# A change to a kernel

A Trainium2 kernel in Tile. Each change is traced through the code before it is run; then its result is given, and at the end why.

## The inputs

From the reference program:

~~~python
D_MODEL = 1024
BATCH = 1
SEQ = 512
DEPTH = 2
N_A_LAYERS = DEPTH // 2
N_B_LAYERS = DEPTH - N_A_LAYERS
SSM_EXPAND = 2
SSM_D_INNER = SSM_EXPAND * D_MODEL
SSM_HEAD_DIM = 64
SSM_HEADS = SSM_D_INNER // SSM_HEAD_DIM
SSM_GROUPS = 4
SSM_HEADS_PER_GROUP = SSM_HEADS // SSM_GROUPS
SSM_STATE = 128
SSM_CONV = 4
SSM_CHUNK = 128
SSM_CONV_DIM = SSM_D_INNER + 2 * SSM_GROUPS * SSM_STATE
SSM_IN_DIM = 2 * SSM_D_INNER + 2 * SSM_GROUPS * SSM_STATE + SSM_HEADS
SB_HEADS = 16
SB_HEAD_DIM = 64
SB_WIDTH = SB_HEADS * SB_HEAD_DIM
SB_BLOCK = 128
D_FF = 2816
FFN_CONV = 3
PLE_DIM = 256
NORM_EPS = 1e-6
SSM_NORM_EPS = 1e-5
kernel_name = "yoco_mamba2_stickbreak_hybrid"
~~~

The reference program's inputs, by name, type and shape:

~~~text
x: float32 [1, 512, 1024]
p: float32 [2, 1, 512, 256]
attn_norm: float32 [2, 1024]
ffn_norm: float32 [2, 1024]
ple_norm: float32 [2, 1024]
ssm_in_proj: float32 [1, 1024, 5152]
ssm_conv_w: float32 [1, 4, 3072]
ssm_conv_b: float32 [1, 3072]
ssm_dt_bias: float32 [1, 32]
ssm_a_log: float32 [1, 32]
ssm_d: float32 [1, 32]
ssm_norm: float32 [1, 2048]
ssm_out_proj: float32 [1, 2048, 1024]
kv_norm: float32 [1024]
w_kv: float32 [1024, 2048]
w_q: float32 [1, 1024, 1024]
w_o: float32 [1, 1024, 1024]
ffn_up: float32 [2, 1024, 5632]
ffn_conv_w: float32 [2, 3, 5632]
ffn_conv_b: float32 [2, 5632]
ffn_down: float32 [2, 2816, 1024]
ple_gate: float32 [2, 1024, 1024]
ple_proj: float32 [2, 256, 1024]
final_norm: float32 [1024]
~~~

## The kernel

This version passes the check below. Parts that the changes do not touch are left out, as marked.

~~~python
from contextlib import ExitStack
import numpy as np
import concourse.bass as bass
import concourse.tile as tile
from concourse import mybir
from concourse._compat import with_exitstack
F32 = mybir.dt.float32
F32R = mybir.dt.float32r
AF = mybir.ActivationFunctionType
ALU = mybir.AluOpType
P = 128
T = 512
NCH = 4
KD = 8
NG = 4
NHEAD = 32
MASKED = -(2.0 ** 100)
def _plan():
    def full(name, kt, ms):
        return [(name, k, m) for m in ms for k in range(kt)]
    o = full("dt", 8, [0]) + full("in", 8, list(range(32, 40)) + [16, 17, 18, 19, 20])
    for q in range(11):
        o += full("in", 8, [q, 21 + q])
    o += full("in", 8, range(11, 16))
    o += [("out", k, m) for m in range(3) for k in range(8)]
    o += [("out", k, m) for m in range(3) for k in range(8, 12)] + full("out", 12, [3])
    o += [("out", k, m) for m in range(4) for k in range(12, 16)]
    o += full("out", 16, range(4, 8))
    for i in "01":
        o += full("up" + i, 8, [f for j in range(22) for f in (j, 22 + j)])
        o += full("dn" + i, 22, range(8))
        o += full("pp" + i, 2, range(8))
        o += full("pg" + i, 8, range(8))
        if i == "0":
            o += full("q", 8, [0]) + full("k", 8, [0]) + full("v", 8, [0])
            o += full("q", 8, [1])
            for p in range(8):
                if p < 7:
                    o += full("k", 8, [p + 1]) + full("v", 8, [p + 1])
                if p < 6:
                    o += full("q", 8, [p + 2])
            o += [("o", k, m) for m in range(3) for k in range(6)]
            o += [("o", k, m) for m in range(3) for k in (6, 7)]
            o += full("o", 8, range(3, 8))
    assert len(o) % 16 == 8
    return o
PLAN = _plan()
NUNIT = len(PLAN) // 8
PRM = {}
_o = 0
# ... lines 51 to 55 left out
    PRM[_n] = (_o, _o + _w)
    _o += _w
NPRM = _o
class Weights:
    def __init__(self, nc, pool, src, ahead=2):
        self.nc, self.pool, self.src, self.ahead = nc, pool, src, ahead
        self.units, self.made, self.pos, self.gains, self.lo = {}, 0, 0, {}, {}
    def make(self, u, between=None):
        nc = self.nc
        raw = self.pool.tile([P, 8, P], F32, tag="raw", name="raw", bufs=3)
        cuts = 2 if u < 2 else 1
        parts = [slice(c * 8 // cuts, (c + 1) * 8 // cuts) for c in range(cuts)]
        for c, part in enumerate(parts):
            nc.sync.dma_start(
                out=raw[:, part].rearrange("p k m -> p (k m)"),
                in_=self.src[u][:, c * KD * P // cuts:(c + 1) * KD * P // cuts],
            )
            if between:
                between()
        name = PLAN[8 * u][0]
        if name in self.gains:
            nc.gpsimd.tensor_tensor(
                out=raw, in0=raw, in1=self.gains[name].unsqueeze(2).to_broadcast([P, 8, P]), op=ALU.mult
            )
        hi = self.pool.tile([P, 8, P], F32R, tag="whi", name="whi", bufs=3)
        lo = self.pool.tile([P, 8, P], F32R, tag="wlo", name="wlo", bufs=3)
        e = nc.gpsimd if self.lo.get(name) == "g" and u > 2 else nc.vector
        for part in parts:
            nc.scalar.copy(out=hi[:, part], in_=raw[:, part])
            e.tensor_tensor(out=lo[:, part], in0=raw[:, part], in1=hi[:, part].bitcast(F32), op=ALU.subtract)
        self.units[u] = (hi, lo)
    def next(self, what):
        assert PLAN[self.pos] == what, (PLAN[self.pos], what)
        u, i = divmod(self.pos, 8)
        while self.made < min(NUNIT, u + 1 + self.ahead):
            self.make(self.made)
            self.made += 1
        self.pos += 1
        hi, lo = self.units[u]
        return hi[:, i], lo[:, i]
@with_exitstack
def tile_yoco(ctx: ExitStack, tc: tile.TileContext, xT, pT, prm, cst, csb, wts, out, dbg=None):
    nc = tc.nc
    V, G, A, PE = nc.vector, nc.gpsimd, nc.scalar, nc.tensor
    const = ctx.enter_context(tc.tile_pool(name="const", bufs=1))
    wp = ctx.enter_context(tc.tile_pool(name="wp", bufs=3))
    sb = ctx.enter_context(tc.tile_pool(name="sb", bufs=1))
    ps = ctx.enter_context(tc.tile_pool(name="ps", bufs=1, space=bass.MemoryType.PSUM))
    ctx.enter_context(tc.manual_schedule(engines={mybir.EngineType.PE}))
    def H(dt=F32, shape=(P, T), name="h"):
        return sb.tile(list(shape), dt, tag="H", name=name, bufs=46)
    def S(tag, bufs, dt=F32, name=None):
        return sb.tile([P, T], dt, tag=tag, name=name or tag, bufs=bufs)
    def acc_bank(name="acc"):
        return ps.tile([P, T], F32, tag="acc", name=name, bufs=3)
    def aux_bank(name="aux"):
        return ps.tile([P, T], F32, tag="aux", name=name, bufs=5)
    ga = const.tile([P, KD], F32, name="ga")
    A.dma_start(out=ga, in_=prm[:, PRM["an0"][0]:PRM["an0"][1]])
    xt, xl = [], iter(range(KD))
    def load_x():
        for _ in range(KD // 2):
            x_k = sb.tile([P, T], F32, tag="X", name="x_k", bufs=8)
            nc.sync.dma_start(out=x_k, in_=xT[:, next(xl)])
            xt.append(x_k)
    wt = Weights(nc, wp, wts)
    wt.make(0, load_x)
    wt.made = 1
    pm = const.tile([P, NPRM], F32, name="pm")
    ct = const.tile([P, 416], F32, name="ct")
    ident, tri, ones, id2 = ct[:, 0:128], ct[:, 128:256], ct[:, 256:384], ct[:, 384:416]
    onesr = const.tile([P, P], F32R, name="onesr")
    mhalf = const.tile([P, 4], F32, name="mhalf")
    G.memset(mhalf, -0.5)
    def par(n):
        return pm[:, PRM[n][0]:PRM[n][1]]
    def split(src, gain=None, hi_eng="a", lo_eng="v"):
        hi, lo = H(F32R, name="hi"), H(F32R, name="lo")
        if gain is None:
            (A.copy if hi_eng == "a" else V.tensor_copy)(out=hi, in_=src)
            (V if lo_eng == "v" else G).tensor_tensor(out=lo, in0=src, in1=hi.bitcast(F32), op=ALU.subtract)
        else:
            A.activation(out=hi, in_=src, func=AF.Identity, scale=gain)
            V.scalar_tensor_tensor(
                out=lo, in0=src, scalar=gain, in1=hi.bitcast(F32), op0=ALU.mult, op1=ALU.subtract
            )
        return hi, lo
    def product(acc, name, m, ks, rhs, start=True, stop=True, hooks=None):
        ks = list(ks)
        for n, k in enumerate(ks):
            if hooks and n in hooks:
                hooks[n]()
            wh, wl = wt.next((name, k, m))
            xh, xl = rhs[k]
            PE.matmul(acc, lhsT=wl, rhs=xh, start=start and n == 0, stop=False)
            PE.matmul(acc, lhsT=wh, rhs=xl, start=False, stop=False)
            PE.matmul(acc, lhsT=wh, rhs=xh, start=False, stop=stop and n == len(ks) - 1)
    class Norm:
        def __init__(self, n, eps, kt, late=False):
            self.n, self.eps, self.kt, self.k, self.r = n, eps, kt, 0, None
            self.late = late
        def add(self, src):
            last = self.k == self.kt - 1
            if self.k == 0:
                self.acc = S("acc_sq", 1)
                A.activation(out=self.acc, in_=src, func=AF.Square)
            else:
                self.sq = S("sq", 2)
                A.activation(out=self.sq, in_=src, func=AF.Square)
                if not (last and self.late):
                    G.tensor_tensor(out=self.acc, in0=self.acc, in1=self.sq, op=ALU.add)
            self.k += 1
        def sums(self):
            pt = aux_bank("nsum")
            parts = [self.acc, self.sq] if self.late else [self.acc]
            for c in range(NCH):
                for n, a in enumerate(parts):
                    PE.matmul(
                        pt[:, c:c + 1], lhsT=a[:, c * P:(c + 1) * P], rhs=ones[:, 0:1],
                        start=n == 0, stop=n == len(parts) - 1,
                    )
            ms = const.tile([P, NCH], F32, tag="ms", name="ms", bufs=2)
            V.tensor_scalar(
                out=ms, in0=pt[:, 0:NCH], scalar1=1.0 / self.n, scalar2=self.eps, op0=ALU.mult, op1=ALU.add
            )
            G.tensor_tensor(out=ms, in0=ms, in1=mhalf, op=ALU.pow)
            self.dg = S("dg", 2, F32R), S("dg", 2, F32R)
            hi, lo = self.dg
            for c in range(NCH):
                cs = slice(c * P, (c + 1) * P)
                V.tensor_scalar(out=hi[:, cs], in0=ident, scalar1=ms[:, c:c + 1], scalar2=None, op0=ALU.mult)
                V.scalar_tensor_tensor(
                    out=lo[:, cs], in0=ident, scalar=ms[:, c:c + 1], in1=hi[:, cs].bitcast(F32),
                    op0=ALU.mult, op1=ALU.subtract,
                )
        def spread(self, copy=True):
            pr = aux_bank("nspr")
            for n, a in enumerate(self.dg):
                PE.matmul(pr, lhsT=onesr, rhs=a, start=n == 0, stop=n == 1)
            self.r = pr
            if copy:
                self.r = S("r", 2)
                A.copy(out=self.r, in_=pr)
    def residual(k, acc, norm, gain):
        V.tensor_tensor(out=xt[k], in0=acc, in1=xt[k], op=ALU.add)
        r = split(xt[k], gain)
        norm.add(xt[k])
        return r
    n0 = Norm(1024, 1e-6, KD)
    xg = []
    for k in range(KD):
        xg.append(split(xt[k], ga[:, k:k + 1]))
    dt_ps = aux_bank()
    product(dt_ps, "dt", 0, range(KD), xg)
    for k in range(KD):
        n0.add(xt[k])
    nc.sync.dma_start(out=ct, in_=cst)
    nc.sync.dma_start(out=pm, in_=prm)
    A.copy(out=onesr, in_=ones)
    for a in (par("scw"), par("scb")):
        V.tensor_scalar(out=a, in0=a, scalar1=0.5, scalar2=None, op0=ALU.mult)
    for i in "01":
        cw = par("fcw" + i).rearrange("p (j two k) -> p j two k", two=2, k=3)[:, :, 0]
        cb = par("fcb" + i).rearrange("p (j two) -> p j two", two=2)[:, :, 0]
        V.tensor_scalar(out=cw, in0=cw, scalar1=0.5, scalar2=None, op0=ALU.mult)
        V.tensor_scalar(out=cb, in0=cb, scalar1=0.5, scalar2=None, op0=ALU.mult)
    def conv(acc, r, w, b, taps, f):
        t = S("t", 2)
        V.tensor_tensor(out=t, in0=acc, in1=r, op=ALU.mult)
# ... lines 225 to 228 left out
        for s in range(1, taps):
            i = f * taps + taps - 1 - s
            V.scalar_tensor_tensor(
                out=c[:, s:], in0=t[:, :T - s], scalar=w[:, i:i + 1], in1=c[:, s:], op0=ALU.mult, op1=ALU.add
            )
        return c
    def xbc_ps(f, hooks=None):
        acc = acc_bank()
        product(acc, "in", 16 + f, range(KD), xg, hooks=hooks)
        return acc
    def xbc(f, acc=None):
        acc = acc or xbc_ps(f)
        c = conv(acc, n0.r, par("scw"), par("scb"), 4, f)
        th = S("th", 1)
        A.activation(out=th, in_=c, func=AF.Tanh)
        o = H(name="xbc") if f < 16 else sb.tile([P, T], F32, tag="X", name="bc", bufs=8)
        V.scalar_tensor_tensor(out=o, in0=th, scalar=1.0, in1=c, op0=ALU.add, op1=ALU.mult)
        return o
    b0 = xbc_ps(16)
    b1 = xbc_ps(17, hooks={0: n0.sums})
    b2 = xbc_ps(18, hooks={0: n0.spread})
    dtr = S("t", 2, name="dtr")
    V.tensor_tensor(out=dtr[0:NHEAD], in0=dt_ps[0:NHEAD], in1=n0.r[0:NHEAD], op=ALU.mult)
    bT = [xbc(16, b0), xbc(17, b1), xbc(18, b2)]
    tok = H(shape=(P, 4, P), name="tok")
    dt, acs, dst, esum = (tok[:, i] for i in range(4))
    tmp = S("d", 4, name="tmp").rearrange("p (i m) -> p i m", m=P)
    xd, u, sx, q_ = (tmp[:, i] for i in range(4))
    tm2 = S("d", 4, name="tm2").rearrange("p (i m) -> p i m", m=P)
    s2, mx, ea, adt = (tm2[:, i] for i in range(4))
    def dt_part1():
        pt = aux_bank()
        for c in range(NCH):
            PE.transpose(
                out=pt[:, c * 32:(c + 1) * 32], in_=dtr[0:NHEAD, c * P:(c + 1) * P], identity=ident[0:32, 0:32]
            )
        V.tensor_tensor(
            out=xd.rearrange("p (c h) -> p c h", c=NCH), in0=pt[:, 0:P].rearrange("p (c h) -> p c h", c=NCH),
            in1=par("dtb").unsqueeze(1).to_broadcast([P, NCH, NHEAD]), op=ALU.add,
        )
        V.tensor_scalar(out=mx, in0=xd, scalar1=0.0, scalar2=None, op0=ALU.max)
        V.scalar_tensor_tensor(out=u, in0=mx, scalar=-2.0, in1=xd, op0=ALU.mult, op1=ALU.add)
        A.activation(out=u, in_=u, func=AF.Exp)
        V.tensor_scalar(out=sx, in0=u, scalar1=2.0, scalar2=None, op0=ALU.add)
        V.reciprocal(out=sx, in_=sx)
        V.tensor_tensor(out=sx, in0=sx, in1=u, op=ALU.mult)
        V.tensor_tensor(out=s2, in0=sx, in1=sx, op=ALU.mult)
        V.tensor_scalar(out=q_, in0=s2, scalar1=1.0 / 15, scalar2=None, op0=ALU.mult)
        for k in (13, 11, 9, 7, 5, 3):
            V.scalar_tensor_tensor(out=q_, in0=q_, scalar=1.0 / k, in1=s2, op0=ALU.add, op1=ALU.mult)
        V.scalar_tensor_tensor(out=q_, in0=q_, scalar=1.0, in1=sx, op0=ALU.add, op1=ALU.mult)
        V.scalar_tensor_tensor(out=dt, in0=q_, scalar=2.0, in1=mx, op0=ALU.mult, op1=ALU.add)
        A.activation(out=ea[:, 0:NHEAD], in_=par("alog"), func=AF.Exp)
        V.scalar_tensor_tensor(
            out=adt.rearrange("p (c h) -> p c h", c=NCH), in0=dt.rearrange("p (c h) -> p c h", c=NCH), scalar=-1.0,
            in1=ea[:, 0:NHEAD].unsqueeze(1).to_broadcast([P, NCH, NHEAD]), op0=ALU.mult, op1=ALU.mult,
        )
    def dt_part2():
        pa = aux_bank()
        PE.matmul(pa[:, 0:P], lhsT=tri, rhs=adt, start=True, stop=True)
        PE.matmul(pa[:, P:2 * P], lhsT=ones, rhs=adt, start=True, stop=True)
        V.tensor_copy(out=acs, in_=pa[:, 0:P])
        V.tensor_tensor(out=dst, in0=pa[:, P:2 * P], in1=acs, op=ALU.subtract)
        A.activation(out=dst, in_=dst, func=AF.Exp)
        A.activation(out=esum, in_=pa[:, P:2 * P], func=AF.Exp)
    rows = H(F32R, name="rows")
    id2r = const.tile([P, 32], F32R, name="id2r")
    def dt_part3():
        pr = aux_bank()
        for c in range(NCH):
            PE.transpose(out=pr[0:NHEAD, c * P:(c + 1) * P], in_=acs[:, c * 32:(c + 1) * 32], identity=ident)
        G.memset(rows.bitcast(F32), 0.0)
        V.tensor_copy(out=rows[0:32], in_=pr[0:32])
        V.tensor_tensor(out=rows[32:64], in0=pr[0:32], in1=rows[0:32].bitcast(F32), op=ALU.subtract)
        A.copy(out=id2r, in_=id2)
    bT.append(xbc(19, xbc_ps(19, hooks={0: dt_part1})))
    cT = [xbc(20), xbc(21), xbc(22, xbc_ps(22, hooks={6: dt_part2})), xbc(23, xbc_ps(23, hooks={4: dt_part3}))]
    def heads(a, g):
        return lambda c: a[:, c * 32 + g * 8:c * 32 + g * 8 + 8].unsqueeze(2).to_broadcast([P, 8, 64])
    def v8(a):
        return a.rearrange("p (h d) -> p h d", h=8)
    xs = {}
    GRP, SEL, PAIR = {}, {}, {}
    def grp_a(g):
        pcb = aux_bank("pcb")
        for c in range(NCH):
            cs = slice(c * P, (c + 1) * P)
            PE.matmul(pcb[:, cs], lhsT=bT[g][:, cs], rhs=cT[g][:, cs], start=True, stop=True)
        cb = H(name="cb")
        V.tensor_tensor(
            out=cb.rearrange("p (c l) -> p c l", c=NCH), in0=pcb.rearrange("p (c l) -> p c l", c=NCH),
            in1=tri.unsqueeze(1).to_broadcast([P, NCH, P]), op=ALU.mult,
        )
        pb = aux_bank("pb")
        for c in range(NCH - 1):
            PE.transpose(out=pb[:, c * P:(c + 1) * P], in_=bT[g][:, c * P:(c + 1) * P], identity=ident)
        btok = H(name="btok")
        A.copy(out=btok[:, 0:3 * P], in_=pb[:, 0:3 * P])
        GRP[g] = dict(cb=cb, btok=btok, xr=[], xrd=[], prev=[None])
    def grp_x(g, c):
        px = aux_bank("px")
        for j in range(4):
            PE.transpose(out=px[:, j * P:(j + 1) * P], in_=xs[4 * g + j][:, c * P:(c + 1) * P], identity=ident)
        x_c = H(name="xr")
        V.tensor_tensor(out=v8(x_c), in0=v8(px), in1=heads(dt, g)(c), op=ALU.mult)
        GRP[g]["xr"].append(x_c)
        if c < NCH - 1:
            xd_c = H(name="xrd")
            G.tensor_tensor(out=v8(xd_c), in0=v8(x_c), in1=heads(dst, g)(c), op=ALU.mult)
            GRP[g]["xrd"].append(xd_c)
    def grp_s(g, c):
        G_ = GRP[g]
        pst = aux_bank("pst")
        PE.matmul(pst, lhsT=G_["btok"][:, c * P:(c + 1) * P], rhs=G_["xrd"][c], start=True, stop=True)
        st = H(name="st")
        if c == 0:
            A.copy(out=st, in_=pst)
        else:
            G.tensor_tensor(out=v8(st), in0=v8(G_["prev"][c]), in1=heads(esum, g)(c), op=ALU.mult)
            V.tensor_tensor(out=st, in0=pst, in1=st, op=ALU.add)
        G_["prev"].append(st)
    def select(q):
        SEL[q // 2] = H(F32R, shape=(P, 4, P), name="sel")
        A.copy(
            out=SEL[q // 2], in_=id2r[:, 2 * q:2 * q + 4].bitcast(F32).unsqueeze(2).to_broadcast([P, 4, P])
        )
    def pair_a(q):
        g, j = divmod(q, 4)
        sel = SEL[q // 2][:, 2 * (q % 2):2 * (q % 2) + 2]
        cb = GRP[g]["cb"]
        mts = []
        for i in range(2):
            h = 2 * q + i
            pb = aux_bank("pbc")
            PE.matmul(pb, lhsT=sel[:, i], rhs=rows, start=True, stop=True)
            d = S("d", 4)
            for c in range(NCH):
                cs = slice(c * P, (c + 1) * P)
                A.activation(
                    out=d[:, cs], in_=pb[:, cs], func=AF.Relu, scale=-1.0, bias=acs[:, c * 32 + h:c * 32 + h + 1]
                )
            A.activation(out=d, in_=d, func=AF.Exp, scale=-1.0)
            (G if i else V).tensor_tensor(out=d, in0=d, in1=cb, op=ALU.mult)
            mts.append(d)
        pe = aux_bank("pe")
        PE.matmul(pe[:, P:], lhsT=sel.rearrange("p i m -> p (i m)")[:, 64:192], rhs=rows[:, P:], start=True, stop=True)
        e = S("e", 2)
        A.activation(out=e[:, P:], in_=pe[:, P:], func=AF.Exp)
        PAIR[q] = (mts, e)
    def pair_b(q, sz):
        g, j = divmod(q, 4)
        mts, e = PAIR.pop(q)
        xr, prev = GRP[g]["xr"], GRP[g]["prev"]
        py = aux_bank("py")
        for c in range(NCH):
            for i in range(2):
                PE.matmul(
                    py[i * 64:(i + 1) * 64, c * P:(c + 1) * P], lhsT=xr[c][:, (2 * j + i) * 64:(2 * j + i + 1) * 64],
                    rhs=mts[i][:, c * P:(c + 1) * P], start=True, stop=True,
                )
        po = aux_bank("po")
        for c in range(1, NCH):
            cs = slice(c * P, (c + 1) * P)
            PE.matmul(po[:, cs], lhsT=prev[c][:, j * P:(j + 1) * P], rhs=cT[g][:, cs], start=True, stop=True)
        V.tensor_tensor(out=e[:, P:], in0=po[:, P:], in1=e[:, P:], op=ALU.mult)
        y = H(name="y")
        V.scalar_tensor_tensor(
            out=y, in0=xs[q], scalar=par("dsk")[:, q:q + 1], in1=py, op0=ALU.mult, op1=ALU.add
        )
        G.tensor_tensor(out=y[:, P:], in0=y[:, P:], in1=e[:, P:], op=ALU.add)
        V.scalar_tensor_tensor(out=y, in0=sz, scalar=0.5, in1=y, op0=ALU.mult, op1=ALU.mult)
        return y
    def z_tile(q, hooks=None):
        acc = acc_bank()
        product(acc, "in", q, range(KD), xg, hooks=hooks)
        t = S("t", 2)
        V.tensor_tensor(out=t, in0=acc, in1=n0.r, op=ALU.mult)
        th = S("th", 1)
        A.activation(out=th, in_=t, func=AF.Tanh, scale=0.5)
        o = H(name="sz")
        V.scalar_tensor_tensor(out=o, in0=th, scalar=1.0, in1=t, op0=ALU.add, op1=ALU.mult)
        return o
    gn = [None] * 16
    gts, gnorm = {}, {}
    def grp_norm(g):
        for j in range(4):
            f = 4 * g + j
            V.scalar_tensor_tensor(
                out=gts[f], in0=gts[f], scalar=par("snw")[:, f:f + 1], in1=gnorm[g].r, op0=ALU.mult, op1=ALU.mult
            )
            if dbg:
                dbg("g", f, gts[f])
            if g == 3:
                gn[f] = split(gts[f])
    for j in range(4):
        xs[j] = xbc(j)
        if j == 1:
            select(0)
        if j == 2:
            grp_a(0)
    pair_a(0)
    xs[4] = xbc(4)
    for c in range(NCH):
        grp_x(0, c)
    szs = {}
    accs = []
    nrm = Norm(1024, 1e-6, KD)
    for q in range(16):
        g, j = divmod(q, 4)
        if j == 0:
            gnorm[g] = Norm(512, 1e-5, 4)
        if q % 2 == 0 and q < 14:
            select(q + 2)
        hk = {4: gnorm[g - 1].spread} if j == 1 and g else None
        if q < 11:
            szs[q] = z_tile(q, hooks=hk)
        elif q < 13:
            szs[2 * q - 11] = z_tile(2 * q - 11)
        elif q == 13:
            szs[15] = z_tile(15, hooks=hk)
        else:
            accs.append(acc_bank())
            product(accs[-1], "out", q - 13, range(8), gn, stop=False)
        if hk:
            grp_norm(g - 1)
        if j == 0:
            grp_s(g, 0)
            grp_s(g, 1)
        if j == 3 and g < 3:
            grp_x(g + 1, 0)
            grp_x(g + 1, 1)
        if q < 15:
            pair_a(q + 1)
        if j == 0:
            grp_s(g, 2)
        if j == 1 and g < 3:
            grp_a(g + 1)
        if q < 11:
            xs[q + 5] = xbc(q + 5)
        elif q < 13:
            szs[2 * q - 10] = z_tile(2 * q - 10)
        if j == 3 and g < 3:
            grp_x(g + 1, 2)
            grp_x(g + 1, 3)
        if j == 0 and g:
            gnorm[g - 1].sums()
        gts[q] = pair_b(q, szs.pop(q))
        gnorm[g].add(gts[q])
        if q == 13:
            for f in range(8):
                gn[f] = split(gts[f])
            accs.append(acc_bank())
            product(accs[-1], "out", 0, range(8), gn, stop=False)
        if q == 14:
            for f in range(8, 12):
                gn[f] = split(gts[f])
    for k in range(KD):
        xt[k] = sb.tile([P, T], F32, tag="X", name="x_k", bufs=8)
        nc.sync.dma_start(out=xt[k], in_=xT[:, k])
    product(accs[0], "out", 0, range(8, 12), gn, start=False, stop=False)
    product(accs[1], "out", 1, range(8, 12), gn, start=False, stop=False, hooks={2: gnorm[3].sums})
    product(accs[2], "out", 2, range(8, 12), gn, start=False, stop=False)
    accs.append(aux_bank("acc3"))
    product(accs[3], "out", 3, range(12), gn, stop=False, hooks={2: gnorm[3].spread})
    grp_norm(3)
    xg = []
    def res_out(m, acc):
        xg.append(residual(m, acc, nrm, par("fn0")[:, m:m + 1]))
        if dbg:
            dbg("x1", m, xt[m])
    for m in range(4):
        product(accs[m], "out", m, range(12, 16), gn, start=False)
        res_out(m, accs[m])
    for m in range(4, KD):
        acc = acc_bank()
        product(acc, "out", m, range(16), gn)
        res_out(m, acc)
    def layer_tail(i, xg, nrm, nrm_next, next_split):
        h, cs, wait = [], [], []
        def glu(acc, f):
            cs.append(conv(acc, nrm.r, par(f"fcw{i}"), par(f"fcb{i}"), 3, f))
            if f % 2:
                c0, c1 = cs[-2:]
                th = S("th", 1)
                A.activation(out=th, in_=c0, func=AF.Tanh)
                V.scalar_tensor_tensor(out=th, in0=th, scalar=1.0, in1=c0, op0=ALU.add, op1=ALU.mult)
                hf = S("d", 4, name="hf")
                G.tensor_tensor(out=hf, in0=th, in1=c1, op=ALU.mult)
                h.append(split(hf))
        for f in range(44):
            acc = acc_bank()
            m = f // 2 + 22 * (f % 2)
            product(acc, f"up{i}", m, range(KD), xg, hooks={0: {6: nrm.sums}, 1: {5: nrm.spread}}.get(f))
            wait.append((acc, f))
            if f >= 1:
                for a_ in wait:
                    glu(*a_)
                wait = []
        nrm = Norm(1024, 1e-6, KD)
# ... lines 528 to 536 left out
        for m in range(KD):
            acc = acc_bank()
            product(acc, f"dn{i}", m, range(22), h)
            xg.append(residual(m, acc, nrm, par(f"pn{i}")[:, m:m + 1]))
            if dbg:
                dbg(f"xf{i}", m, xt[m])
        pp = []
        for m in range(KD):
            acc = acc_bank()
            product(acc, f"pp{i}", m, range(2), pk)
            pp_m = H(name="pp")
            A.copy(out=pp_m, in_=acc)
            pp.append(pp_m)
        nrm.sums()
        res = []
        for m in range(KD):
            acc = acc_bank()
            product(acc, f"pg{i}", m, range(KD), xg, hooks={4: nrm.spread} if m == 0 else None)
            t = S("t", 2)
            V.tensor_tensor(out=t, in0=acc, in1=nrm.r, op=ALU.mult)
            A.activation(out=t, in_=t, func=AF.Tanh, scale=0.5)
            V.scalar_tensor_tensor(out=t, in0=t, scalar=1.0, in1=pp[m], op0=ALU.add, op1=ALU.mult)
            V.scalar_tensor_tensor(out=xt[m], in0=t, scalar=0.5, in1=xt[m], op0=ALU.mult, op1=ALU.add)
            if next_split:
                res.append(split(xt[m]))
            nrm_next.add(xt[m])
            if not next_split:
                res.append(H(name="xo"))
                A.activation(out=res[m], in_=xt[m], func=AF.Identity, scale=par("fin")[:, m:m + 1])
            if dbg:
                dbg(f"xp{i}", m, xt[m])
        return res
    n_kv = Norm(1024, 1e-6, KD)
    wt.gains = {"q": par("an1"), "k": par("kvn"), "v": par("kvn")}
    xg = layer_tail(0, xg, nrm, n_kv, True)
    cbt = S("d", 4, name="cbt")
    nc.sync.dma_start(out=cbt, in_=csb)
    cr = H(F32R, name="cr")
    A.copy(out=cr, in_=cbt)
    ntri, nones, mask = cr[:, 0:128], cr[:, 128:256], cr[:, 256:512]
    identr = const.tile([P, P], F32R, name="identr")
    A.copy(out=identr, in_=ident)
    LO = [slice(0, 64), slice(64, 128)]
    qs, ks, vs = {}, {}, {}
    def proj(name, m, hooks=None):
        acc = acc_bank()
        product(acc, name, m, range(KD), xg, hooks=hooks)
        return acc
    def q_split(p, acc):
        t = S("t", 2)
        V.scalar_tensor_tensor(out=t, in0=acc, scalar=0.125, in1=n_kv.r, op0=ALU.mult, op1=ALU.mult)
        qs[p] = []
        for i in range(2):
            me, ot = LO[i], LO[1 - i]
            qh, ql = H(F32R, name="qh"), H(F32R, name="ql")
            V.tensor_copy(out=qh[me], in_=t[me])
            V.tensor_copy(out=qh[ot], in_=t[me])
            V.tensor_tensor(out=ql[me], in0=t[me], in1=qh[me].bitcast(F32), op=ALU.subtract)
            V.tensor_copy(out=ql[ot], in_=ql[me].bitcast(F32))
            qs[p].append((qh, ql))
    def k_split(p, acc):
        t = S("t", 2)
        V.tensor_tensor(out=t, in0=acc, in1=n_kv.r, op=ALU.mult)
        ks[p] = []
        for i in range(2):
            me, ot = LO[i], LO[1 - i]
            kk = H(F32R, name="kk")
            V.tensor_copy(out=kk[me], in_=t[me])
            V.tensor_tensor(out=kk[ot], in0=t[me], in1=kk[me].bitcast(F32), op=ALU.subtract)
            ks[p].append(kk)
    def v_evac(p, acc):
        t = S("t", 2, name="v")
        V.tensor_tensor(out=t, in0=acc, in1=n_kv.r, op=ALU.mult)
        vs[p] = t
    def v_split(p):
        t = vs[p]
        pv = acc_bank("pv")
        for c in range(NCH):
            PE.transpose(out=pv[:, c * P:(c + 1) * P], in_=t[:, c * P:(c + 1) * P], identity=ident)
        pv4 = pv.rearrange("p (c i d) -> p c i d", c=NCH, i=2)
        vs[p] = []
        for i in range(2):
            vv = H(F32R, shape=(P, NCH, 2, 64), name="vv")
            A.copy(out=vv[:, :, 0], in_=pv4[:, :, i])
            V.tensor_tensor(out=vv[:, :, 1], in0=pv4[:, :, i], in1=vv[:, :, 0].bitcast(F32), op=ALU.subtract)
            vs[p].append(vv)
    PARTS = [[(0, 2, 0), (1, 2, 256)], [(0, 3, 0), (0, 1, 128)], [(1, 3, 0), (1, 1, 128)], [(0, 0, 0)], [(1, 0, 0)]]
    def scores(p, parts):
        z = aux_bank("z")
        for n, (i, b, c0) in enumerate(parts):
# ... lines 627 to 642 left out
    def att_a(p):
        zs, es, sp = [], [], []
        for n, parts in enumerate(PARTS):
            z = scores(p, parts)
            e = S("d", 4, name="e") if n < 3 else S("c", 3, name="e")
            A.activation(out=e, in_=z, func=AF.Abs)
            last = A.activation(out=e, in_=e, func=AF.Exp, scale=-1.0)
            zs.append(z)
            es.append(e)
        with tc.issue_after(last.ins):
            for z, e in zip(zs, es):
                ln = A.activation(out=e, in_=e, func=AF.Ln, bias=1.0)
        for z, e in zip(zs, es):
            V.scalar_tensor_tensor(out=e, in0=z, scalar=0.0, in1=e, op0=ALU.max, op1=ALU.add)
            hi, lo = H(F32R, name="sh"), H(F32R, name="sl")
            V.tensor_copy(out=hi, in_=e)
            G.tensor_tensor(out=lo, in0=e, in1=hi.bitcast(F32), op=ALU.subtract)
            sp.append((hi, lo))
        return zs, sp, ln
    def att_b(p, zs, sp, ln):
        s2, sa, sc = sp[0], sp[1], sp[2]
        more = {
            1: [(384, 512, sa, 0), (256, 512, s2, 0)],
            0: [(128, 256, sa, 0), (384, 512, sc, 0)],
            2: [(384, 512, sc, 0), (256, 512, s2, 256)],
            3: [(128, 512, sa, 128), (256, 512, s2, 0), (384, 512, sa, 0)],
            4: [(128, 512, sc, 128), (256, 512, s2, 256), (384, 512, sc, 0)],
        }
        ws = {}
        for n in (1, 0, 2, 3, 4):
            z = zs[n]
            mm = [(z, ntri, s_) for s_ in sp[n]]
            for c0, c1, t_, f0 in more[n]:
                mm += [(z[:, c0:c1], nones, s_[:, f0:f0 + c1 - c0]) for s_ in t_]
            for k, (o_, l_, r_) in enumerate(mm):
                PE.matmul(o_, lhsT=l_, rhs=r_, start=False, stop=k == len(mm) - 1, skip_group_check=True)
            w = S("c", 3, name="w")
            with tc.issue_after(ln.ins):
                A.activation(out=w, in_=z, func=AF.Exp)
            hi, lo = H(F32R, name="wh"), H(F32R, name="wl")
            V.tensor_copy(out=hi, in_=w)
            (V if n > 2 else G).tensor_tensor(out=lo, in0=w, in1=hi.bitcast(F32), op=ALU.subtract)
            ws[n] = (hi, lo)
        return ws
    o_f = []
    def att_c(p, ws):
        ot = S("ot", 8)
        for i in range(2):
            po = acc_bank("pav")
            mm = []
            for b, t_, f0 in ((0, ws[3 + i], 0), (1, ws[1 + i], 128), (2, ws[0], i * 256), (3, ws[1 + i], 0)):
                mm += [(po[:, b * P:], vs[p][i][:, b], s_[:, f0:f0 + T - b * P]) for s_ in t_]
            for n, (o_, l_, r_) in enumerate(mm):
                PE.matmul(
                    o_, lhsT=l_.rearrange("p a d -> p (a d)"), rhs=r_, start=n == 0, stop=n == len(mm) - 1,
                )
            tp = S("th", 1, name="tp")
            with tc.high_priority(offset=300):
                A.copy(out=tp[0:64], in_=po[64:128])
                V.tensor_tensor(out=ot[LO[i]], in0=po[0:64], in1=tp[0:64], op=ALU.add)
        if dbg:
            dbg("o", p, ot)
        o_f.append(ot)
    qa = proj("q", 0, hooks={7: n_kv.sums})
    ka = proj("k", 0, hooks={5: n_kv.spread})
    q_split(0, qa)
    k_split(0, ka)
    v_evac(0, proj("v", 0))
    qa = proj("q", 1)
    v_split(0)
    q_split(1, qa)
    ws = None
    o_t = [None] * 8
    for p in range(8):
        zz = att_a(p)
        if p:
            att_c(p - 1, ws)
        if p < 7:
            kp = proj("k", p + 1)
            with tc.high_priority(offset=200):
                k_split(p + 1, kp)
            vp = proj("v", p + 1)
            with tc.high_priority(offset=200):
                v_evac(p + 1, vp)
        if p == 6:
            for k in range(6):
                o_t[k] = split(o_f[k], hi_eng="v", lo_eng="g" if k % 2 else "v")
        if p == 7:
            o_t[6] = split(o_f[6], hi_eng="v")
            accs = [acc_bank(), acc_bank()]
            product(accs[0], "o", 0, range(6), o_t, stop=False)
            product(accs[1], "o", 1, range(6), o_t, stop=False)
        ws = att_b(p, *zz)
        if p < 7:
            v_split(p + 1)
        if p < 6:
            q_split(p + 2, proj("q", p + 2))
    att_c(7, ws)
    accs += [acc_bank()]
    o_t[7] = split(o_f[7], hi_eng="v")
    product(accs[2], "o", 2, range(6), o_t, stop=False)
    nrm = Norm(1024, 1e-6, KD)
    xg = []
    for m in range(KD):
        if m < 3:
            acc = accs[m]
            product(acc, "o", m, [6, 7], o_t, start=False)
        else:
            acc = acc_bank()
            product(acc, "o", m, range(KD), o_t)
        xg.append(residual(m, acc, nrm, par("fn1")[:, m:m + 1]))
        if dbg:
            dbg("x4", m, xt[m])
    n_f = Norm(1024, 1e-6, KD, late=True)
    xo = layer_tail(1, xg, nrm, n_f, False)
    n_f.sums()
    n_f.spread()
    for k in range(KD):
        (G if k in (1, 4, 6) else V).tensor_tensor(out=xo[k], in0=xo[k], in1=n_f.r, op=ALU.mult)
        nc.sync.dma_start(out=out[:, k], in_=xo[k])
def _feat(v):
    return np.ascontiguousarray(v.reshape(-1, P, *v.shape[1:]).swapaxes(0, 1)).reshape(P, -1)
def _layout(i):
    a = {k: np.asarray(v) for k, v in i.items()}
    d = {}
    d["xT"] = np.ascontiguousarray(a["x"][0].T.reshape(KD, P, T).transpose(1, 0, 2))
    d["pT"] = np.ascontiguousarray(a["p"][:, 0].transpose(0, 2, 1).reshape(2, 2, P, T).transpose(0, 2, 1, 3))
    up_order = [o for j in range(22) for o in (j, 22 + j)]
# ... lines 771 to 783 left out
    ident = np.eye(P, dtype=np.float32)
# ... lines 785 to 804 left out
_ORDER = ["xT", "pT", "prm", "cst", "csb", "wts"]
def kernel(**inputs):
# ... lines 807 to 812 left out
    for name in _ORDER:
        arrays[f"in_{name}"] = lay[name]
        args.append(nc.dram_tensor(f"in_{name}", lay[name].shape, F32, kind="ExternalInput").ap())
    args.append(nc.dram_tensor("out_0", (P, KD, T), F32, kind="ExternalOutput").ap())
# ... lines 817 to 822 left out
~~~

## The check

Each version is built for the chip and then run in the instruction-level simulator with its race detector on. The run must end, and the outputs must be finite and agree with the reference within bounds. A version can fail by a data race, a semaphore race, a deadlock, NaN or inf, wrong values, a read of memory that it has not written, or a refusal by the build. The simulator fills memory that was never written with NaN and refuses most reads of bytes that still belong to an earlier tile. Tile gives a tile its slot at its first write; tiles of one tag take their slots in the order in which the code first writes them, while other ready work may be reordered; a deadlock over slots is found when the kernel is built.

## Change 1, to the kernel above

~~~diff
--- before.py
+++ after.py
@@ -1,4 +1,5 @@
 from contextlib import ExitStack
+from functools import partial
 import numpy as np
 import concourse.bass as bass
 import concourse.tile as tile
@@ -39,9 +40,8 @@
                     o += full("k", 8, [p + 1]) + full("v", 8, [p + 1])
                 if p < 6:
                     o += full("q", 8, [p + 2])
-            o += [("o", k, m) for m in range(3) for k in range(6)]
-            o += [("o", k, m) for m in range(3) for k in (6, 7)]
-            o += full("o", 8, range(3, 8))
+            o += full("o", 6, range(3)) + [("o", 6, m) for m in range(3)] + full("o", 7, [3, 4, 5])
+            o += [("o", 7, m) for m in range(6)] + full("o", 8, [6, 7])
     assert len(o) % 16 == 8
     return o
 PLAN = _plan()
@@ -59,7 +59,7 @@
 class Weights:
     def __init__(self, nc, pool, src, ahead=2):
         self.nc, self.pool, self.src, self.ahead = nc, pool, src, ahead
-        self.units, self.made, self.pos, self.gains, self.lo = {}, 0, 0, {}, {}
+        self.units, self.made, self.pos, self.gains = {}, 0, 0, {}
     def make(self, u, between=None):
         nc = self.nc
         raw = self.pool.tile([P, 8, P], F32, tag="raw", name="raw", bufs=3)
@@ -79,7 +79,7 @@
             )
         hi = self.pool.tile([P, 8, P], F32R, tag="whi", name="whi", bufs=3)
         lo = self.pool.tile([P, 8, P], F32R, tag="wlo", name="wlo", bufs=3)
-        e = nc.gpsimd if self.lo.get(name) == "g" and u > 2 else nc.vector
+        e = nc.gpsimd if name == "in" and 2 < u and (u < 16 or u % 2) else nc.vector
         for part in parts:
             nc.scalar.copy(out=hi[:, part], in_=raw[:, part])
             e.tensor_tensor(out=lo[:, part], in0=raw[:, part], in1=hi[:, part].bitcast(F32), op=ALU.subtract)
@@ -129,8 +129,9 @@
     G.memset(mhalf, -0.5)
     def par(n):
         return pm[:, PRM[n][0]:PRM[n][1]]
-    def split(src, gain=None, hi_eng="a", lo_eng="v"):
-        hi, lo = H(F32R, name="hi"), H(F32R, name="lo")
+    def split(src, gain=None, hi_eng="a", lo_eng="v", hi=None, lo=None):
+        hi = hi or H(F32R, name="hi")
+        lo = lo or H(F32R, name="lo")
         if gain is None:
             (A.copy if hi_eng == "a" else V.tensor_copy)(out=hi, in_=src)
             (V if lo_eng == "v" else G).tensor_tensor(out=lo, in0=src, in1=hi.bitcast(F32), op=ALU.subtract)
@@ -153,49 +154,56 @@
     class Norm:
         def __init__(self, n, eps, kt, late=False):
             self.n, self.eps, self.kt, self.k, self.r = n, eps, kt, 0, None
-            self.late = late
-        def add(self, src):
+            self.late, self.acc = late, S("acc_sq", 1)
+        def add(self, src, cuts=1):
             last = self.k == self.kt - 1
-            if self.k == 0:
-                self.acc = S("acc_sq", 1)
-                A.activation(out=self.acc, in_=src, func=AF.Square)
-            else:
-                self.sq = S("sq", 2)
-                A.activation(out=self.sq, in_=src, func=AF.Square)
-                if not (last and self.late):
-                    G.tensor_tensor(out=self.acc, in0=self.acc, in1=self.sq, op=ALU.add)
+            t = self.acc if self.k == 0 else S("sq", 2)
+            for c in range(cuts):
+                cs = slice(c * T // cuts, (c + 1) * T // cuts)
+                A.activation(out=t[:, cs], in_=src[:, cs], func=AF.Square)
+            self.sq = t
+            if self.k and not (last and self.late):
+                G.tensor_tensor(out=self.acc, in0=self.acc, in1=t, op=ALU.add)
             self.k += 1
         def sums(self):
             pt = aux_bank("nsum")
-            parts = [self.acc, self.sq] if self.late else [self.acc]
-            for c in range(NCH):
-                for n, a in enumerate(parts):
+            for n, a in enumerate([self.acc, self.sq] if self.late else [self.acc]):
+                for c in range(NCH):
                     PE.matmul(
                         pt[:, c:c + 1], lhsT=a[:, c * P:(c + 1) * P], rhs=ones[:, 0:1],
-                        start=n == 0, stop=n == len(parts) - 1,
+                        start=n == 0 and c == 0, stop=n == int(self.late) and c == NCH - 1, skip_group_check=True,
                     )
             ms = const.tile([P, NCH], F32, tag="ms", name="ms", bufs=2)
             V.tensor_scalar(
                 out=ms, in0=pt[:, 0:NCH], scalar1=1.0 / self.n, scalar2=self.eps, op0=ALU.mult, op1=ALU.add
             )
             G.tensor_tensor(out=ms, in0=ms, in1=mhalf, op=ALU.pow)
-            self.dg = S("dg", 2, F32R), S("dg", 2, F32R)
-            hi, lo = self.dg
-            for c in range(NCH):
-                cs = slice(c * P, (c + 1) * P)
+            cut = [slice(c * P, (c + 1) * P) for c in range(NCH)]
+            if self.late:
+                self.dg = [S("dg", 2)]
+                for c, cs in enumerate(cut):
+                    if c % 2:
+                        A.activation(out=self.dg[0][:, cs], in_=ident, func=AF.Identity, scale=ms[:, c:c + 1])
+                    else:
+                        V.tensor_scalar(
+                            out=self.dg[0][:, cs], in0=ident, scalar1=ms[:, c:c + 1], scalar2=None, op0=ALU.mult
+                        )
+                return
+            hi, lo = self.dg = S("dg", 2, F32R), S("dg", 2, F32R)
+            for c, cs in enumerate(cut):
                 V.tensor_scalar(out=hi[:, cs], in0=ident, scalar1=ms[:, c:c + 1], scalar2=None, op0=ALU.mult)
                 V.scalar_tensor_tensor(
                     out=lo[:, cs], in0=ident, scalar=ms[:, c:c + 1], in1=hi[:, cs].bitcast(F32),
                     op0=ALU.mult, op1=ALU.subtract,
                 )
-        def spread(self, copy=True):
-            pr = aux_bank("nspr")
+        def spread(self):
+            self.pr = aux_bank("nspr")
             for n, a in enumerate(self.dg):
-                PE.matmul(pr, lhsT=onesr, rhs=a, start=n == 0, stop=n == 1)
-            self.r = pr
-            if copy:
-                self.r = S("r", 2)
-                A.copy(out=self.r, in_=pr)
+                PE.matmul(
+                    self.pr, lhsT=ones if self.late else onesr, rhs=a, start=n == 0, stop=n == len(self.dg) - 1
+                )
+            self.r = S("r", 2)
+            A.copy(out=self.r, in_=self.pr)
     def residual(k, acc, norm, gain):
         V.tensor_tensor(out=xt[k], in0=acc, in1=xt[k], op=ALU.add)
         r = split(xt[k], gain)
@@ -247,8 +255,9 @@
     b0 = xbc_ps(16)
     b1 = xbc_ps(17, hooks={0: n0.sums})
     b2 = xbc_ps(18, hooks={0: n0.spread})
-    dtr = S("t", 2, name="dtr")
-    V.tensor_tensor(out=dtr[0:NHEAD], in0=dt_ps[0:NHEAD], in1=n0.r[0:NHEAD], op=ALU.mult)
+    dtr = S("e", 2, name="dtr")
+    with tc.high_priority(offset=200):
+        V.tensor_tensor(out=dtr[0:NHEAD], in0=dt_ps[0:NHEAD], in1=n0.r[0:NHEAD], op=ALU.mult)
     bT = [xbc(16, b0), xbc(17, b1), xbc(18, b2)]
     tok = H(shape=(P, 4, P), name="tok")
     dt, acs, dst, esum = (tok[:, i] for i in range(4))
@@ -262,6 +271,9 @@
             PE.transpose(
                 out=pt[:, c * 32:(c + 1) * 32], in_=dtr[0:NHEAD, c * P:(c + 1) * P], identity=ident[0:32, 0:32]
             )
+        with tc.high_priority(offset=400):
+            dt_chain(pt)
+    def dt_chain(pt):
         V.tensor_tensor(
             out=xd.rearrange("p (c h) -> p c h", c=NCH), in0=pt[:, 0:P].rearrange("p (c h) -> p c h", c=NCH),
             in1=par("dtb").unsqueeze(1).to_broadcast([P, NCH, NHEAD]), op=ALU.add,
@@ -330,12 +342,13 @@
         for j in range(4):
             PE.transpose(out=px[:, j * P:(j + 1) * P], in_=xs[4 * g + j][:, c * P:(c + 1) * P], identity=ident)
         x_c = H(name="xr")
-        V.tensor_tensor(out=v8(x_c), in0=v8(px), in1=heads(dt, g)(c), op=ALU.mult)
-        GRP[g]["xr"].append(x_c)
-        if c < NCH - 1:
-            xd_c = H(name="xrd")
-            G.tensor_tensor(out=v8(xd_c), in0=v8(x_c), in1=heads(dst, g)(c), op=ALU.mult)
-            GRP[g]["xrd"].append(xd_c)
+        with tc.high_priority(offset=150):
+            V.tensor_tensor(out=v8(x_c), in0=v8(px), in1=heads(dt, g)(c), op=ALU.mult)
+            GRP[g]["xr"].append(x_c)
+            if c < NCH - 1:
+                xd_c = H(name="xrd")
+                G.tensor_tensor(out=v8(xd_c), in0=v8(x_c), in1=heads(dst, g)(c), op=ALU.mult)
+                GRP[g]["xrd"].append(xd_c)
     def grp_s(g, c):
         G_ = GRP[g]
         pst = aux_bank("pst")
@@ -418,8 +431,7 @@
             )
             if dbg:
                 dbg("g", f, gts[f])
-            if g == 3:
-                gn[f] = split(gts[f])
+            gn[f] = split(gts[f], hi=S("ot", 8, F32R) if f < 8 else None)
     for j in range(4):
         xs[j] = xbc(j)
         if j == 1:
@@ -439,7 +451,7 @@
             gnorm[g] = Norm(512, 1e-5, 4)
         if q % 2 == 0 and q < 14:
             select(q + 2)
-        hk = {4: gnorm[g - 1].spread} if j == 1 and g else None
+        hk = {7: gnorm[g - 1].spread} if j == 1 and g else None
         if q < 11:
             szs[q] = z_tile(q, hooks=hk)
         elif q < 13:
@@ -453,43 +465,34 @@
             grp_norm(g - 1)
         if j == 0:
             grp_s(g, 0)
-            grp_s(g, 1)
-        if j == 3 and g < 3:
-            grp_x(g + 1, 0)
-            grp_x(g + 1, 1)
         if q < 15:
             pair_a(q + 1)
         if j == 0:
-            grp_s(g, 2)
+            grp_s(g, 1)
         if j == 1 and g < 3:
             grp_a(g + 1)
+        hx = {3: partial(grp_s, g, 2)} if j == 0 else None
+        if j == 3 and g < 3:
+            hx = {n: partial(grp_x, g + 1, c) for c, n in enumerate((1, 3, 5, 7))}
         if q < 11:
-            xs[q + 5] = xbc(q + 5)
+            xs[q + 5] = xbc(q + 5, xbc_ps(q + 5, hooks=hx))
         elif q < 13:
-            szs[2 * q - 10] = z_tile(2 * q - 10)
-        if j == 3 and g < 3:
-            grp_x(g + 1, 2)
-            grp_x(g + 1, 3)
+            szs[2 * q - 10] = z_tile(2 * q - 10, hooks=hx)
         if j == 0 and g:
             gnorm[g - 1].sums()
         gts[q] = pair_b(q, szs.pop(q))
         gnorm[g].add(gts[q])
         if q == 13:
-            for f in range(8):
-                gn[f] = split(gts[f])
             accs.append(acc_bank())
             product(accs[-1], "out", 0, range(8), gn, stop=False)
-        if q == 14:
-            for f in range(8, 12):
-                gn[f] = split(gts[f])
     for k in range(KD):
         xt[k] = sb.tile([P, T], F32, tag="X", name="x_k", bufs=8)
         nc.sync.dma_start(out=xt[k], in_=xT[:, k])
     product(accs[0], "out", 0, range(8, 12), gn, start=False, stop=False)
-    product(accs[1], "out", 1, range(8, 12), gn, start=False, stop=False, hooks={2: gnorm[3].sums})
-    product(accs[2], "out", 2, range(8, 12), gn, start=False, stop=False)
+    product(accs[1], "out", 1, range(8, 12), gn, start=False, stop=False)
+    product(accs[2], "out", 2, range(8, 12), gn, start=False, stop=False, hooks={1: gnorm[3].sums})
     accs.append(aux_bank("acc3"))
-    product(accs[3], "out", 3, range(12), gn, stop=False, hooks={2: gnorm[3].spread})
+    product(accs[3], "out", 3, range(12), gn, stop=False, hooks={4: gnorm[3].spread})
     grp_norm(3)
     xg = []
     def res_out(m, acc):
@@ -553,13 +556,22 @@
             acc = acc_bank()
             product(acc, f"pg{i}", m, range(KD), xg, hooks={4: nrm.spread} if m == 0 else None)
             t = S("t", 2)
-            V.tensor_tensor(out=t, in0=acc, in1=nrm.r, op=ALU.mult)
-            A.activation(out=t, in_=t, func=AF.Tanh, scale=0.5)
-            V.scalar_tensor_tensor(out=t, in0=t, scalar=1.0, in1=pp[m], op0=ALU.add, op1=ALU.mult)
-            V.scalar_tensor_tensor(out=xt[m], in0=t, scalar=0.5, in1=xt[m], op0=ALU.mult, op1=ALU.add)
+            cuts = 1 if next_split or m < KD - 1 else 2
+            for c in range(cuts):
+                cs = slice(c * T // cuts, (c + 1) * T // cuts)
+                V.tensor_tensor(out=t[:, cs], in0=acc[:, cs], in1=nrm.r[:, cs], op=ALU.mult)
+                A.activation(out=t[:, cs], in_=t[:, cs], func=AF.Tanh, scale=0.5)
+            for c in range(cuts):
+                cs = slice(c * T // cuts, (c + 1) * T // cuts)
+                V.scalar_tensor_tensor(
+                    out=t[:, cs], in0=t[:, cs], scalar=1.0, in1=pp[m][:, cs], op0=ALU.add, op1=ALU.mult
+                )
+                V.scalar_tensor_tensor(
+                    out=xt[m][:, cs], in0=t[:, cs], scalar=0.5, in1=xt[m][:, cs], op0=ALU.mult, op1=ALU.add
+                )
             if next_split:
                 res.append(split(xt[m]))
-            nrm_next.add(xt[m])
+            nrm_next.add(xt[m], cuts)
             if not next_split:
                 res.append(H(name="xo"))
                 A.activation(out=res[m], in_=xt[m], func=AF.Identity, scale=par("fin")[:, m:m + 1])
@@ -684,11 +696,11 @@
             (V if n > 2 else G).tensor_tensor(out=lo, in0=w, in1=hi.bitcast(F32), op=ALU.subtract)
             ws[n] = (hi, lo)
         return ws
-    o_f = []
-    def att_c(p, ws):
-        ot = S("ot", 8)
+    o_t = []
+    def att_c(p, ws, bank=acc_bank):
+        ot = S("e", 2)
         for i in range(2):
-            po = acc_bank("pav")
+            po = bank("pav")
             mm = []
             for b, t_, f0 in ((0, ws[3 + i], 0), (1, ws[1 + i], 128), (2, ws[0], i * 256), (3, ws[1 + i], 0)):
                 mm += [(po[:, b * P:], vs[p][i][:, b], s_[:, f0:f0 + T - b * P]) for s_ in t_]
@@ -702,17 +714,17 @@
                 V.tensor_tensor(out=ot[LO[i]], in0=po[0:64], in1=tp[0:64], op=ALU.add)
         if dbg:
             dbg("o", p, ot)
-        o_f.append(ot)
-    qa = proj("q", 0, hooks={7: n_kv.sums})
-    ka = proj("k", 0, hooks={5: n_kv.spread})
+        o_t.append(split(ot, hi_eng="v", lo_eng="g" if p < 7 else "v", lo=S("ot", 8, F32R)))
+    qa = proj("q", 0)
+    ka = proj("k", 0, hooks={2: n_kv.sums})
+    va = proj("v", 0, hooks={1: n_kv.spread})
     q_split(0, qa)
     k_split(0, ka)
-    v_evac(0, proj("v", 0))
+    v_evac(0, va)
     qa = proj("q", 1)
     v_split(0)
     q_split(1, qa)
     ws = None
-    o_t = [None] * 8
     for p in range(8):
         zz = att_a(p)
         if p:
@@ -724,29 +736,32 @@
             vp = proj("v", p + 1)
             with tc.high_priority(offset=200):
                 v_evac(p + 1, vp)
-        if p == 6:
-            for k in range(6):
-                o_t[k] = split(o_f[k], hi_eng="v", lo_eng="g" if k % 2 else "v")
         if p == 7:
-            o_t[6] = split(o_f[6], hi_eng="v")
-            accs = [acc_bank(), acc_bank()]
-            product(accs[0], "o", 0, range(6), o_t, stop=False)
-            product(accs[1], "o", 1, range(6), o_t, stop=False)
+            for m in (1, 2):
+                accs.append(acc_bank())
+                product(accs[m], "o", m, range(6), o_t, stop=False)
         ws = att_b(p, *zz)
         if p < 7:
             v_split(p + 1)
         if p < 6:
             q_split(p + 2, proj("q", p + 2))
-    att_c(7, ws)
-    accs += [acc_bank()]
-    o_t[7] = split(o_f[7], hi_eng="v")
-    product(accs[2], "o", 2, range(6), o_t, stop=False)
+        if p == 6:
+            accs = [acc_bank()]
+            product(accs[0], "o", 0, range(6), o_t, stop=False)
+    for m in range(3):
+        product(accs[m], "o", m, [6], o_t, start=False, stop=False)
+    for m in (3, 4):
+        accs.append(aux_bank("acc_o"))
+        product(accs[m], "o", m, range(7), o_t, stop=False)
+    att_c(7, ws, aux_bank)
+    accs.append(aux_bank("acc_o"))
+    product(accs[5], "o", 5, range(7), o_t, stop=False)
     nrm = Norm(1024, 1e-6, KD)
     xg = []
     for m in range(KD):
-        if m < 3:
+        if m < 6:
             acc = accs[m]
-            product(acc, "o", m, [6, 7], o_t, start=False)
+            product(acc, "o", m, [7], o_t, start=False)
         else:
             acc = acc_bank()
             product(acc, "o", m, range(KD), o_t)
@@ -758,7 +773,8 @@
     n_f.sums()
     n_f.spread()
     for k in range(KD):
-        (G if k in (1, 4, 6) else V).tensor_tensor(out=xo[k], in0=xo[k], in1=n_f.r, op=ALU.mult)
+        g = k in (1, 4, 6)
+        (G if g else V).tensor_tensor(out=xo[k], in0=xo[k], in1=n_f.r if g else n_f.pr, op=ALU.mult)
         nc.sync.dma_start(out=out[:, k], in_=xo[k])
 def _feat(v):
     return np.ascontiguousarray(v.reshape(-1, P, *v.shape[1:]).swapaxes(0, 1)).reshape(P, -1)
~~~

### Trace

1. Hunks, in order.
 - Import `partial`. `_plan` reorders only the "o" entries.
 - `Weights` loses `self.lo`; the low half for "in" units goes partly to `nc.gpsimd`.
 - `split` takes `hi`/`lo` tiles from the caller.
 - `Norm` calls `S("acc_sq", 1)` in the constructor; `add` can cut; `sums` uses one `start`; the late norm uses one F32 `dg`; `spread` keeps `self.pr`.
 - `dtr` moves to tag "e"; the dt chain and `grp_x` get priority.
 - `grp_norm` now splits every group, hi into "ot" for f < 8.
 - `grp_x` and `grp_s(g, 2)` become hooks inside products.
 - The last gate tile is cut in two.
 - `att_c` writes `ot` in "e", splits at once (hi in H, lo in "ot"), and can take aux banks.
 - The "o" products are re-banked; the final multiply reads `n_f.pr`.

2. Plan against calls. The plan gives m 0..2 with k 0..5, then k 6 for m 0..2, then m 3, 4, 5 with k 0..6, then k 7 for m 0..5, then m 6, 7 with eight k. The code runs m 0 at the end of p = 6, m 1 and 2 at p = 7, `[6]` for three m, `range(7)` for 3, 4 and, after `att_c(7)`, for 5, then `[7]` for m < 6, then full. Totals 18+3+21+6+16 = 64, as before, so the assert holds. The p = 6 product reads `o_t[0..5]`; `att_c(5)` runs in p = 6 and appends index 5. `o_t[6]` is appended at p = 7, before `[6]`.

3. Does an early `S("acc_sq", 1)` deadlock with one buffer? `nrm` is created before the q loop and `n_kv` before `layer_tail(0)`. A slot is taken at first write, in `add`, and the adds come in the order of the sums: gnorm[0], its `sums` at q = 4, before gnorm[1].add(gts[4]). That order is sound.

4. `sums` with one `start`. The first matmul (c = 0) has `start` and M = 128, so it clears the bits of the bank over all four quadrants. Columns 1..3 then find clear bits and overwrite; the second part of the late norm finds set bits and adds. The Trainium skill's PSUM page allows exactly this: `first_mm` only on the first matmul of the bank, disjoint columns. Values hold. `skip_group_check=True` already accompanies similar partial groups in `att_b`.

5. Late norm: `dg` is F32 and `ones` is F32, so operand types match. The loop writes all four column blocks, two on ACT and two on VectorE. `n_f.pr` as `in1` is one PSUM input on VectorE; GpSimd takes `n_f.r`, in SBUF. Legal on both.

6. `hi or H(...)`: truth of a tile was already used in `acc = acc or xbc_ps(f)`. `dt_chain` is defined after `dt_part1` but before the hook runs. Neither fails.

7. GpSimd low half: `raw`, `hi`, `lo` are all SBUF, and GpSimd subtracts into F32R elsewhere. Only left-out lines could still use `wt.lo`; no printed line does.

8. H has 46 slots: does the earlier splitting overfill it? At q = 5 `grp_norm(0)` replaces each y by one H lo, with hi in "ot" (8 slots, f 0..7). Live then: xg 16, tok and rows 2, cb/xr/st 8, xs 5, y 5, sz 1, sel 1 = 38, plus one in transit. At q = 9 the like sum is 42, plus one. At q = 13 f 8..11 take two each, but the xg tiles have their last reader in `z_tile(15)`, just before. This place has room.

9. q = 11 is the tightest: xg 16, tok and rows 2, xr 4, st 3, cb and btok 2, xs 5, y or lo 11, sz 1, sel 1 = 45. Hooks 1, 3, 5, 7 issue px0..px3. xr0 makes 46; xrd0 waits, so px1, px2, px3 hold three aux banks. PE runs on to `pair_b(11)`: py and po make five of five. Pair_a(12)'s banks drain through ACT and need no H. The py and po matmuls release xr 4 and st 3; the seven waiting tiles (xrd0, xr1, xrd1, xr2, xrd2, xr3, sz12) refill to 46. y11 then needs a slot: PE reaches `grp_s(3, 0)`, whose pst needs only a bank (po is freed by the `e` multiply), and it releases xrd0. The cycle does not close.

10. q = 12 now puts `pair_a(13)` between `grp_s` 0 and 1. st0 may wait while holding one bank; `pair_a` needs no H tile, and "d" holds mts 12 and 13, four of four. pst1 frees xrd1, and pst2 at hook 3 frees xrd2 and btok. With sz14 the count is again 46; y12 waits for `z_tile(15)`, whose first products release xg[0]. Progress continues. At q = 7 the base is 41; xrd2 and xr3 wait with one px bank held, and py/po free seven.

11. Hook arguments: `partial` binds g and c. At q = 3 `grp_x(1, c)` reads xs 4..7, the last made at q = 2. `grp_s(g, 2)` at hook 3 reads `prev[2]`, appended by `grp_s(g, 1)` before it. Hook 7 exists in an eight-step product.

12. Attention H count, end of p = 5: qs 8, ks 2, vs 4, ws 10, xg 16, cr 1, o_t hi 5 = 46. Exactly full. Then `att_a(6)` releases 6 by its scores and wants 10 for sp. The last four wait for `att_c(5)`, whose matmuls use acc banks and the finished ws; they need no H tile, and they release 12. `ot` is in "e", lo in "ot", whose gn tenants ended with the "out" products. After p = 6 xg is gone. Full, but not stuck.

13. Banks at the end: accs 0..2 fill the three acc banks; `att_c(6)` finds two free beside accs[0], and accs 1, 2 follow its evacuation. accs 3, 4, two pav and accs[5] make five aux, after the z banks drain through `w`. At the start of attention qa, ka, va take three acc banks; `n_kv.spread` is issued inside va, before `q_split` reads `n_kv.r`, and q 1 takes the bank q_split frees.

14. Cut gate tile: both halves of `t`, `xt[m]` and `sq` are written before whole reads. `dtr` is written in rows 0..31 and read only there. Parts of `layer_tail`, `conv` and `scores` are left out and are not judged.

15. Weighing: no certain fault. The riskiest new use is the H tag at exactly 46 with `o_t` hi tiles; it is closed by `po = bank("pav")`, which lets PE free ws without an H slot. A slot deadlock is the leftover risk. Forecast: it should pass.

Verdict before the run: it passes the check (chance of passing: 82 in 100).

### Result

The version passed the check.

## Why change 1 passed

A near version deadlocked:

~~~text
DeadlockException: Deadlock detected!
Tile y_2184 (needed by I-2185, InstTensorScalarPtr from kernel.py::400) is waiting for a slot of tag 'H' of pool 'sb' (bufs=46); all of that tag's slots are held by cb_1684, hi_101, hi_105, hi_109, hi_113, hi_117, hi_121, hi_125, hi_129, hi_1642, hi_1646, hi_1650, hi_1654, lo_102, lo_106, lo_110, lo_114, lo_118, lo_122, lo_126, lo_130, rows_359, sel_2035, st_2076, st_2080, st_2107, sz_2072, tok_356, xbc_1421, xbc_1559, xbc_1732, xbc_1856, xbc_2012, xbc_2150, xr_1944, xr_1965, xr_1980, xr_1995, y_1023, y_1157, y_1281, y_1437, y_1593, y_1748, y_1872, y_2028.
[cut]
~~~

From that version to this one (the hunks that bear on the fault; 14 others are left out):

~~~diff
--- before.py
+++ after.py
@@ -130,7 +130,7 @@
     def par(n):
         return pm[:, PRM[n][0]:PRM[n][1]]
-    def split(src, gain=None, hi_eng="a", lo_eng="v", inplace=False):
-        hi = H(F32R, name="hi")
-        lo = src.bitcast(F32R) if inplace else H(F32R, name="lo")
+    def split(src, gain=None, hi_eng="a", lo_eng="v", hi=None, lo=None):
+        hi = hi or H(F32R, name="hi")
+        lo = lo or H(F32R, name="lo")
         if gain is None:
             (A.copy if hi_eng == "a" else V.tensor_copy)(out=hi, in_=src)
@@ -424,5 +432,5 @@
             if dbg:
                 dbg("g", f, gts[f])
-            gn[f] = split(gts[f], inplace=True)
+            gn[f] = split(gts[f], hi=S("ot", 8, F32R) if f < 8 else None)
     for j in range(4):
         xs[j] = xbc(j)
~~~

The easiest place to break is tag "H" (46 slots) in the gate loop, where all sixteen `xg` tiles must stay until `z_tile(15)`.

The near version's message lists every holder: `xg` 16, `tok` and `rows` 2, `cb` 1, `xr` 4, `st` 3, `xbc` 6, `sel` 1, `sz` 1, eight `y` and four later `hi`. That is 46, and `y_2184` needs the 47th. Eight `y` and one group of `hi` place this at q = 8. The first write of `y` is the last reader of `xs[8]`, and the last write of `y` in `pair_b` is the last reader of `sz`, so neither can leave before `y` gets its slot.

The lines that differ are in `split` and `grp_norm`. With `inplace=True`, `lo` was `src.bitcast(F32R)`, so each `y` stayed, and `hi` took one more H slot: two per feature. Now `hi=S("ot", 8, F32R) if f < 8 else None` puts the first eight `hi` in a tag idle until attention, and `lo` takes an H slot while `y` is released: one per feature. At q = 8 that leaves 42, and `y` is the 43rd. Features 8 to 11 take two each only at q = 13, after `z_tile(15)` has read `xg`.

The rule, from the message and the check: a first write waits until a slot of its tag is free.

On a chip. No chip run of this version is shown, and a pass in the simulator leaves that open.

The trace in hindsight. The forecast was right. Step 8 decided it: it counts the early splitting with `hi` in "ot" and one H `lo` per `y`. Recounted, its 38 at q = 5 and 42 at q = 9 hold, as do 45 at q = 11, 46 at q = 12, 41 at q = 7 and 46 at the end of p = 5. The last step named attention as the riskiest place, while the near version stuck in the gate loop at q = 8; step 8 covers that place without listing q = 8 itself. The pass settles the doubts over slots in steps 9, 10 and 12 for this build. Step 14 left `conv`, `scores` and part of `layer_tail` unjudged.

To carry over. When a split is moved earlier into a loop whose slot tag is nearly full, count the slots each split item holds until its last reader, and add the next tile's first write; reusing a tile's bytes in place also keeps its slot.
